# A change to a kernel

A Trainium2 kernel in Tile. Each change is traced through the code before it is run; then its result is given, and at the end why.

## The inputs

From the reference program:

~~~python
D_MODEL = 1024
BATCH = 1
SEQ = 512
DEPTH = 2
EXPAND = 2
D_MIX = EXPAND * D_MODEL
D_CONV = D_MIX // 2
D_RET = D_MIX - D_CONV
CONV_GROUPS = 8
CONV_K = 3
RET_HEADS = 8
RET_HEAD_DIM = D_RET // RET_HEADS
CHUNK = 128
ROPE_BASE = 10000.0
NORM_EPS = 1e-6
IN_COLS = 4 * D_CONV + 4 * D_RET
kernel_name = "hybrid_shortconv_retention_parallel_heads"
_drawn_inputs = setup_inputs
def setup_inputs(seed: int = 0) -> dict:
    key = jax.random.key(seed)
    kx, kp, kn1, kw1, kc, kw2, kn2 = jax.random.split(key, 7)
    x = jax.random.normal(kx, (BATCH, SEQ, D_MODEL), jnp.float32)
    offsets = jax.random.randint(kp, (BATCH, 1), 0, 1024, dtype=jnp.int32)
    positions = offsets + jnp.arange(SEQ, dtype=jnp.int32)[None, :]
    pre_norm = 1.0 + 0.05 * jax.random.normal(kn1, (DEPTH, D_MODEL), jnp.float32)
    w_in = jax.random.normal(kw1, (DEPTH, D_MODEL, IN_COLS), jnp.float32) * D_MODEL ** -0.5
    conv_w = jax.random.normal(kc, (DEPTH, CONV_K, D_CONV), jnp.float32) * CONV_K ** -0.5
    w_out = jax.random.normal(kw2, (DEPTH, D_MIX, D_MODEL), jnp.float32) * D_MIX ** -0.5
    post_norm = 1.0 + 0.05 * jax.random.normal(kn2, (DEPTH, D_MODEL), jnp.float32)
    return {"x": x, "positions": positions, "pre_norm": pre_norm, "w_in": w_in,
            "conv_w": conv_w, "w_out": w_out, "post_norm": post_norm}
def setup_inputs(seed=0):
    import zlib
    import numpy as np
    out = dict(_drawn_inputs(seed))
    spreads = {}
    factors = {}
    for name, (base, spread) in spreads.items():
        noise = np.random.default_rng([zlib.crc32(name.encode()), seed]).standard_normal(out[name].shape)
        drawn = base * np.exp(spread * noise) if base else spread * noise
        out[name] = __import__('jax').numpy.asarray(drawn.astype(out[name].dtype))
    for name, factor in factors.items():
        out[name] = (out[name] * factor).astype(out[name].dtype)
    return out
~~~

## The kernel

This version passes the check below. Parts that the changes do not touch are left out, as marked.

~~~python
from contextlib import ExitStack
import numpy as np
import concourse.bass as bass
from concourse import mybir
from concourse._compat import with_exitstack
F32 = mybir.dt.float32
F32R = mybir.dt.float32r
BF16 = mybir.dt.bfloat16
I32 = mybir.dt.int32
AF = mybir.ActivationFunctionType
ALU = mybir.AluOpType
P = 128
DEPTH = 2
SEQ = 512
D = 1024
NT = SEQ // P
NK = D // P
NKP = NK // 2
HEADS = 8
HD = 128
NPAIR = HEADS // 2
NCT = 8
NG = 16
NE = 16
NEP = NE // 2
EPS = 1e-6
NWARM = 10
def _two_pi_parts():
    rest = 2.0 * np.pi
    parts = []
    for bits in (8, 8, 8):
        e = np.floor(np.log2(abs(rest)))
        q = 2.0 ** (e - bits + 1)
        part = np.trunc(rest / q) * q
        parts.append(float(part))
        rest -= part
    parts.append(float(np.float32(rest)))
    return parts
INV_FREQ = "0000803fd7af5d3f11f93f3fe03d263f9af50f3fcf53f93e9be8d73e1bf8ba3e9be8a13e04358c3e23d4723eed47523e8718363e40b01d3e778d083ed67fec3dcdcccc3d7859b13d0d94993d4dfe843dc255663d3f76473d15ba2c3d4893153de386013dd254e03c4f43c23c8b39a83c39ad913c334d7c3cf27b5a3c11333d3c0ad7233c2de10d3cb0b9f53b15cad43b9c44b83bcc919f3b772e8a3b0e526f3b383e4f3b0f77333b0d691b3b6f94063b2815e93a5cd7c93a8ec9ae3a0e5c973a6f12833ae201633a8c94443a443b2a3a166a133aac4fff392517dd39d774bf3960cba53972928f3915a87839e453573953773a391679213972d40b39e22cf238"
C_INVF = 0
C_MASK = C_INVF + HD // 2
C_ID = C_MASK + P
C_VT = C_ID + P
C_EPS = C_VT + NT * HEADS
C_END = C_EPS + NT * HEADS
# ... lines 46 to 54 left out
    vt = np.exp(-lg[None, None, :] * tok[:, :, None]) * HD**-0.5
# ... lines 56 to 60 left out
def hybrid_trunk(ctx: ExitStack, tc, x, x_t, positions, pre_g, post_g, w_in, w_out, conv_w, consts, out):
    nc = tc.nc
    PSUM = bass.MemoryType.PSUM
    cpool = ctx.enter_context(tc.tile_pool(name="cpool", bufs=1))
    xpool = ctx.enter_context(tc.tile_pool(name="xpool", bufs=1))
    hpool = ctx.enter_context(tc.tile_pool(name="hpool", bufs=1))
    wpool = ctx.enter_context(tc.tile_pool(name="wpool", bufs=3))
    rpool = ctx.enter_context(tc.tile_pool(name="rpool", bufs=1))
    tpool = ctx.enter_context(tc.tile_pool(name="tpool", bufs=1))
    dpool = ctx.enter_context(tc.tile_pool(name="dpool", bufs=1, space=bass.MemoryType.DRAM))
    mm = ctx.enter_context(tc.tile_pool(name="mm", bufs=1, space=PSUM))
    aux = ctx.enter_context(tc.tile_pool(name="aux", bufs=2, space=PSUM))
    def split(dst_h, dst_l, src):
        nc.scalar.activation(out=dst_h, in_=src, func=AF.Copy)
        nc.vector.tensor_tensor(out=dst_l, in0=src, in1=dst_h.bitcast(F32), op=ALU.subtract)
    def split_scaled(dst_h, dst_l, src, scale):
        nc.scalar.activation(out=dst_h, in_=src, func=AF.Copy, scale=scale)
        nc.vector.scalar_tensor_tensor(
            out=dst_l, in0=src, scalar=scale, in1=dst_h.bitcast(F32), op0=ALU.mult, op1=ALU.subtract
        )
    AREAS = {0: dict(h="AB", s="CD", m="EF", o="CDAB"), 1: dict(h="EF", s="AB", m="CD", o="ABEF")}
    def area(tag, name, shape, dtype):
        return hpool.tile(shape, dtype, name=name, tag=tag)
    loads, entries, last_use = [], [], {}
    def load(src):
        loads.append(src)
        return len(loads) - 1
    def entry(name, ls, sums, src):
        i = len(entries)
        entries.append((ls, sums, src))
        for j in list(ls) + [a for t in sums for a in t if isinstance(a, int)] + [src]:
            last_use[j] = i
        return i
    FIRST = ("p2", "p1", "c0a", "c0b", "p6", "p7", "p5", "p4", "p3")
    OTHER = ("c0", "p1", "p7", "p6", "p2", "p5", "p4", "p3")
    def order_of(l, p):
        return FIRST if l and p == 0 else OTHER
    at = {}
# ... lines 99 to 159 left out
    NRAW = 9
    raws, ws = {}, {}
    def fetch(limit):
        done = len(ws) - 1
        while len(raws) < len(loads):
            j = len(raws)
            if first_use[j] > limit or (j >= NRAW and last_use[j - NRAW] > done):
                return
            raws[j] = wpool.tile([P, 2, 512], F32, name=f"raw{j}", tag="raw", bufs=NRAW)
            for kk in range(2) if j == 0 else (slice(0, 2),):
                if j < NKP:
                    ks = 2 * j + kk if j == 0 else slice(2 * j, 2 * j + 2)
                    nc.sync.dma_start(out=xT[:, ks, :], in_=x_t[j, :, kk, :])
                nc.sync.dma_start(out=raws[j][:, kk, :], in_=loads[j][:, kk, :])
    first_use = {}
    for i, (ls, _, _) in enumerate(entries):
# ... lines 176 to 178 left out
    def sums_to(n):
        while summed[0] <= min(n, len(entries) - 1):
            i = summed[0]
            for dst, a, op, b in entries[i][1]:
                nc.vector.tensor_tensor(out=raws[dst], in0=raws[a], in1=raws[b], op=getattr(ALU, op))
            summed[0] += 1
    def prepare(n):
        while len(ws) <= min(n, len(entries) - 1):
            i = len(ws)
            fetch(i + 1)
            sums_to(i + 1)
            wh = wpool.tile([P, 2, 512], F32R, name=f"wh{i}", tag="wh")
            wl = wpool.tile([P, 2, 512], F32R, name=f"wl{i}", tag="wl")
            if i < NKP:
                for kk in range(2):
                    k = 2 * i + kk
                    split_scaled(hTh0[:, k, :], hTl0[:, k, :], xT[:, k, :], pre_c[:, 0, k : k + 1])
                    if i == 0:
                        split(wh[:, kk, :], wl[:, kk, :], raws[0][:, kk, :])
            if i:
                split(wh, wl, raws[entries[i][2]])
            ws[i] = (wh, wl)
            fetch(i + 9)
    warm = cpool.tile([P, 1], F32, name="warm")
    nc.vector.memset(warm, 0.0)
    nc.scalar.activation(out=warm, in_=warm, func=AF.Silu)
    pre_c = cpool.tile([P, DEPTH, NK], F32, name="pre_c")
    nc.scalar.dma_start(out=pre_c, in_=pre_g)
    xT = area("E", "xT", [P, NK, SEQ], F32)
    hTh0 = area("A", "hTh0", [P, NK, SEQ], F32R)
    hTl0 = area("B", "hTl0", [P, NK, SEQ], F32R)
    fetch(3)
    zero = tpool.tile([P, D], BF16, name="zero", tag="junk")
    nc.vector.memset(zero[:, :512], 0.0)
    pz = aux.tile([P, 512], F32, name="pz", tag="aux")
    for i in range(NWARM):
        nc.tensor.matmul(out=pz, lhsT=zero[:, :P], rhs=zero[:, :512], start=True, stop=True)
    prepare(2)
    cst = cpool.tile([P, C_END], F32, name="cst")
    cw = cpool.tile([P, DEPTH, 3, NCT], F32, name="cw")
    pos_i = tpool.tile([P, NT], I32, name="pos_i", tag="pos")
    ident = cst[:, C_ID : C_ID + P]
    mask = cst[:, C_MASK : C_MASK + P]
    vtab = cst[:, C_VT : C_VT + NT * HEADS].rearrange("p (t h) -> p t h", h=HEADS)
    etab = cst[:, C_EPS : C_EPS + NT * HEADS].rearrange("p (t h) -> p t h", h=HEADS)
    mhalf = cpool.tile([P, 8], F32, name="mhalf")
    nc.vector.memset(mhalf, -0.5)
    cos_t = cpool.tile([P, NT, HD // 2], F32, name="cos_t")
    sin_t = cpool.tile([P, NT, 2, HD // 2], F32, name="sin_t")
    sx = [rpool.tile([P, NT], F32, name=f"sx{l}", tag="sx", bufs=2) for l in range(DEPTH)]
    xt = {}
    spill = [dpool.tile([P, D], F32, name=f"spill{t}") for t in range(NT)]
    def load_x(l, t):
        xt[t] = xpool.tile([P, D], F32, name=f"x_{l}_{t}", tag=f"x{t}")
        nc.sync.dma_start(out=xt[t], in_=x[t * P : (t + 1) * P, :] if l < 1 else spill[t])
    def load_rest():
        nc.sync.dma_start(out=cst, in_=consts)
        for t in range(NT):
            load_x(-1, t)
        nc.sync.dma_start(out=pos_i, in_=positions)
        nc.sync.dma_start(out=cw, in_=conv_w)
    def rotary_tables():
        pos = tpool.tile([P, NT], F32, name="pos", tag="posf")
        ang = tpool.tile([P, NT, HD // 2], F32, name="ang", tag="sz", padded_shape=[P, NT, P])
        nn = tpool.tile([P, NT, HD // 2], F32, name="nn", tag="acc", padded_shape=[P, NT, P])
        nc.vector.tensor_copy(out=pos, in_=pos_i)
        for t in range(NT):
            nc.vector.tensor_scalar(
                out=ang[:, t, :], in0=cst[:, C_INVF : C_INVF + HD // 2], scalar1=pos[:, t : t + 1], scalar2=None,
                op0=ALU.mult,
            )
        big = 1.5 * 2.0**23
        nc.vector.tensor_scalar(
            out=nn, in0=ang, scalar1=float(1.0 / (2.0 * np.pi)), scalar2=big, op0=ALU.mult, op1=ALU.add
        )
        nc.vector.tensor_scalar(out=nn, in0=nn, scalar1=big, scalar2=None, op0=ALU.subtract)
        for part in _two_pi_parts():
            nc.vector.scalar_tensor_tensor(
                out=ang, in0=nn, scalar=-part, in1=ang, op0=ALU.mult, op1=ALU.add
            )
        pi = 3.1415925
        nc.vector.tensor_scalar(out=ang, in0=ang, scalar1=pi, scalar2=-pi, op0=ALU.min, op1=ALU.max)
        nc.scalar.activation(out=sin_t[:, :, 1, :], in_=ang, func=AF.Sin)
        nc.scalar.activation(out=sin_t[:, :, 0, :], in_=sin_t[:, :, 1, :], func=AF.Copy, scale=-1.0)
        nc.scalar.activation(out=ang, in_=ang, func=AF.Abs)
        nc.vector.tensor_scalar(
            out=ang, in0=ang, scalar1=-1.0, scalar2=float(np.pi / 2), op0=ALU.mult, op1=ALU.add
        )
        nc.scalar.activation(out=cos_t, in_=ang, func=AF.Sin)
    def square_sum(l, t):
        junk = tpool.tile([P, D], BF16, name=f"jx_{l}_{t}", tag="junk", bufs=1)
        sq = nc.scalar.activation(out=junk, in_=xt[t], func=AF.Square, accum_out=sx[l][:, t : t + 1])
        if l:
            tc.keep_in_program_order(sq)
    def token_factors(l):
        vx = rpool.tile([P, NT], F32, name=f"vx{l}", tag="vx", bufs=1)
        rx = rpool.tile([P, NT], F32, name=f"rx{l}", tag="rx", bufs=1)
        r2 = rpool.tile([P, NT], F32, name=f"r2{l}", tag="r2", bufs=1)
        vt = rpool.tile([P, NT, HEADS], F32, name=f"vt{l}", tag="vt", bufs=1)
        et = rpool.tile([P, NT, HEADS], F32, name=f"et{l}", tag="et", bufs=1)
# ... lines 279 to 284 left out
    def factor_rows(l, rx):
        rb = tpool.tile([P, NT, P], F32, name=f"rb{l}", tag="u", bufs=1, padded_shape=[P, NT, P + 1])
        nc.vector.tensor_copy(out=rb, in_=rx.unsqueeze(2).to_broadcast([P, NT, P]))
        ps = aux.tile([P, SEQ], F32, name=f"psr{l}", tag="aux")
        for t in range(NT):
            nc.tensor.transpose(out=ps[:, t * P : (t + 1) * P], in_=rb[:, t, :], identity=ident)
        row = cpool.tile([P, SEQ], F32, name=f"row{l}", tag="row")
        row2 = cpool.tile([P, SEQ], F32, name=f"row2{l}", tag="row2")
        nc.scalar.activation(out=row, in_=ps, func=AF.Copy)
        nc.scalar.activation(out=row2, in_=ps, func=AF.Square)
        return row, row2
    def mm3(ps, ah, al, bh, bl, first, last, more=False):
        nc.tensor.matmul(out=ps, lhsT=ah, rhs=bh, start=first, stop=False, skip_group_check=more)
        nc.tensor.matmul(out=ps, lhsT=ah, rhs=bl, start=False, stop=False, skip_group_check=more)
        nc.tensor.matmul(out=ps, lhsT=al, rhs=bh, start=False, stop=last, skip_group_check=more)
    cursor = [0]
    banks = ["mm0", "mm1", "mm2"]
    def bank(name):
        tag = banks.pop(0)
        return tag, mm.tile([P, 2, 512], F32, name=name, tag=tag)
    def step_done(i):
        cursor[0] = i
        prepare(i + 2)
    def run_units(steps, targets, operands, hooks=None):
        base = cursor[0]
        n = 1 + max(u for us, _ in steps for u in us)
        pairs = [bank(f"mm{base}_{i}") for i in range(len(targets) // 2)]
        ps = {t: pairs[i // 2][1][:, i % 2, :] for i, t in enumerate(targets)}
        for i, (us, ts) in enumerate(steps):
            for t in ts or targets:
                for u in us:
                    wh, wl = ws[base + u]
                    for kk in range(2):
                        mm3(ps[t], *operands(t, 2 * u + kk, wh[:, kk, :], wl[:, kk, :]),
                            u == 0 and kk == 0, u == n - 1 and kk == 1)
            step_done(base + min([u for later, _ in steps[i + 1 :] for u in later], default=n))
            for fn in (hooks or {}).get(i, ()):
                fn()
        banks.extend(tag for tag, _ in pairs)
        return [ps[t] for t in targets]
    def conv_half(l, ps, half, base, hooks):
        s = slice(256 * half, 256 * half + 256)
        for u in range(NKP):
# ... lines 328 to 335 left out
            for fn in hooks.get(u, ()):
                fn()
    def singles(a, b):
        return tuple(((u,), None) for u in range(a, b))
    JOINT = (((0, 1), None),) + singles(2, NKP)
    def stationary_tokens(halves):
        def operands(t, e, wh, wl):
            s = slice(t * P, (t + 1) * P)
            ah, al = halves[e // 8]
            return ah[:, e % 8, s], al[:, e % 8, s], wh, wl
        return operands
    def stationary_weights(ah, al):
        def operands(m, k, wh, wl):
            s = slice(m * P, (m + 1) * P)
            return wh[:, s], wl[:, s], ah[:, k, :], al[:, k, :]
        return operands
    NSUM = {"p5": 0, "p7": 1, "p6": 2, "p3": 3}
    def block_sums(l, raw, Sh, Sl):
        def blk(i, j):
            return raw[:, 4 * (j - 1) : 4 * j, 256 * (i - 1) : 256 * i]
        def parts(f, src):
            split(Sh[:, f], Sl[:, f], src)
        nc.vector.tensor_tensor(out=blk(2, 2), in0=blk(2, 2), in1=blk(2, 1), op=ALU.subtract)
        nc.vector.tensor_tensor(out=blk(2, 1), in0=blk(2, 1), in1=blk(1, 1), op=ALU.subtract)
        parts(1, blk(2, 1))
        nc.vector.scalar_tensor_tensor(
            out=blk(1, 1), in0=blk(2, 2), scalar=-1.0, in1=blk(1, 1), op0=ALU.mult, op1=ALU.subtract
        )
        parts(2, blk(1, 1))
        parts(0, blk(2, 2))
        nc.vector.tensor_tensor(out=blk(1, 2), in0=blk(1, 1), in1=blk(1, 2), op=ALU.add)
        parts(3, blk(1, 2))
    def seven(l, p, hTh, hTl, Sh, Sl, hooks, factors, between=None):
        order = [o for o in order_of(l, p) if o != "c0"]
        early = order[0] == "p2"
        if early:
            tags = [banks.pop(0) for _ in range(3)]
            X, W, A = [mm.tile([P, 2, 512], F32, name=f"ps_{l}_{p}_{i}", tag=t) for i, t in enumerate(tags)]
            where = dict(p1=W, p6=W, p5=W, p3=W, p2=X)
        else:
            tags, pst = zip(*[bank(f"ps_{l}_{p}_{i}") for i in range(3)])
            W, X, Y = pst
            where = dict(p1=W, p6=W, p5=W, p3=W, p2=X, p7=Y, p4=Y)
        VZ, O = [], {}
        R = {}
        def operand(prod, k, t):
            s = slice(t * P, (t + 1) * P)
            if prod in NSUM:
                f = NSUM[prod]
                return Sh[:, f, k, s], Sl[:, f, k, s]
            k0, t0 = {"p1": (0, 0), "p2": (4, 0), "p4": (4, 2)}[prod]
            s = slice((t0 + t) * P, (t0 + t + 1) * P)
            return hTh[:, k0 + k, s], hTl[:, k0 + k, s]
        def copy(name, src, tag, **kw):
            r = rpool.tile([P, 2, 512], F32, name=f"{name}_{l}_{p}", tag=tag, **kw)
            nc.scalar.activation(out=r, in_=src, func=AF.Copy)
            return r
        def first_vz():
            VZ.append(xpool.tile([P, NT, 256], F32, name=f"v_{l}_{p}", tag="x0"))
            VZ.append(xpool.tile([P, NT, 256], F32, name=f"z_{l}_{p}", tag="x1"))
            take_vz(l, p, 0, R[1], *VZ, *factors())
        def behind(prod):
            if prod == "p1":
                R[1] = copy("r1", W, "qk", padded_shape=[P, 4, 512])
            elif prod == "p7":
                R[7] = copy("r7", where["p7"], "R", bufs=2)
            elif prod == "p6":
                R[2] = copy("r2", W, "R", bufs=2)
            if prod == ("p1" if early else "p2"):
                nc.vector.tensor_tensor(out=R[1], in0=X, in1=R[1], op=ALU.add)
            if prod == ("p7" if early else "p2"):
                first_vz()
            if prod == "p5":
                nc.vector.tensor_tensor(out=R[7], in0=W, in1=R[7], op=ALU.add)
                O[1] = rope(l, p, 1, R[7])
            elif prod == "p4":
                nc.vector.tensor_tensor(out=R[2], in0=where["p4"], in1=R[2], op=ALU.add)
                take_vz(l, p, 1, R[2], *VZ, *factors())
            elif prod == "p3":
                O[0] = rope(l, p, 0, W)
        for prod in order:
            base = at[l, p, prod]
            if prod == "c0a":
                A = A.rearrange("p a (b n) -> p (a b) n", b=2)
                conv_half(l, A, 0, base, {u: hooks.get((prod, u), ()) for u in range(NKP)})
                continue
            if prod == "c0b":
                B = mm.tile([P, 4, 256], F32, name=f"cb_{l}_{p}", tag=tags[0])
                conv_half(l, B, 1, base, {u: hooks.get((prod, u), ()) for u in range(NKP)})
                between((A, B))
                where["p7"] = where["p4"] = mm.tile([P, 2, 512], F32, name=f"psy_{l}_{p}", tag=tags[2])
                continue
            for u in range(2):
                wh, wl = ws[base + u]
                for t in range(2):
                    for kk in range(2):
                        k = 2 * u + kk
                        ah, al = operand(prod, k, t)
                        first = prod in ("p1", "p2", "p7") and k == 0
                        mm3(where[prod][:, t, :], ah, al, wh[:, kk, :], wl[:, kk, :], first, k == 3,
                            prod in ("p6", "p5", "p3", "p4"))
                step_done(base + u + 1)
                for fn in hooks.get((prod, u), ()):
                    fn()
            behind(prod)
        banks.extend((tags[0], tags[2], tags[1]) if early else (tags[1], tags[2], tags[0]))
        return *VZ, O
    def take_vz(l, p, half, src, V, Z, rx, vt):
        for i in range(2):
            t = 2 * half + i
            for h in range(2):
                s = slice(h * HD, (h + 1) * HD)
                nc.scalar.activation(
                    out=V[:, t, s], in_=src[:, i, s], func=AF.Copy, scale=vt[:, t, 2 * p + h : 2 * p + h + 1]
                )
            nc.scalar.activation(
                out=Z[:, t, :], in_=src[:, i, 256:512], func=AF.Silu, scale=rx[:, t : t + 1]
            )
    def rope(l, p, half, src):
        o = xpool.tile([P, 2, 512], F32, name=f"o_{l}_{p}_{half}", tag=f"x{2 + half}")
        H = HD // 2
        for i in range(2):
            t = 2 * half + i
            t1 = tpool.tile([P, 4, 2, H], F32, name=f"t1_{l}_{p}_{t}", tag="cc")
            t2 = tpool.tile([P, 4, 2, H], F32, name=f"t2_{l}_{p}_{t}", tag="sz")
            s4 = src[:, i, :].rearrange("p (g a d) -> p g a d", g=4, a=2)
            nc.vector.tensor_tensor(
                out=t1.rearrange("p g a d -> p (g a) d"), in0=s4.rearrange("p g a d -> p (g a) d"),
                in1=cos_t[:, t, :].unsqueeze(1).to_broadcast([P, 8, H]), op=ALU.mult,
            )
            for a in range(2):
                nc.vector.tensor_tensor(
                    out=t2[:, :, a, :], in0=s4[:, :, 1 - a, :],
                    in1=sin_t[:, t, a, :].unsqueeze(1).to_broadcast([P, 4, H]), op=ALU.mult,
                )
            nc.vector.tensor_tensor(
                out=o[:, i, :], in0=t1.rearrange("p g a d -> p (g a d)"),
                in1=t2.rearrange("p g a d -> p (g a d)"), op=ALU.add,
            )
        return o
    class Retention:
        def __init__(self, l, p, V, Z, O, et, m):
            self.l, self.p, self.V, self.Z, self.O = l, p, V, Z, O
            self.et, self.m = et, m
            self.tag = f"{l}_{p}"
            self.sT, self.S = [], [None]
            self.qkT = rpool.tile([P, 4, SEQ], F32, name=f"qkT_{self.tag}", tag="qk")
        def turn(self, t):
            ps = aux.tile([P, 4, P], F32, name=f"pt_{self.tag}_{t}", tag="aux")
            for j in range(4):
                nc.tensor.transpose(
                    out=ps[:, j, :], in_=self.O[t // 2][:, t % 2, j * P : (j + 1) * P], identity=ident
                )
            nc.scalar.activation(out=self.qkT[:, :, t * P : (t + 1) * P], in_=ps, func=AF.Copy)
        def scores(self, b):
            pss = aux.tile([P, 4, P], F32, name=f"pss_{self.tag}_{b}", tag="aux")
            for j in range(4):
                t, h = 2 * b + j // 2, j % 2
                s = slice(t * P, (t + 1) * P)
                nc.tensor.matmul(
                    out=pss[:, j, :], lhsT=self.qkT[:, 2 + h, s], rhs=self.qkT[:, h, s], start=True, stop=True
                )
            s = rpool.tile([P, 4, P], F32, name=f"sT_{self.tag}_{b}", tag="sT", bufs=2)
            nc.vector.tensor_tensor(
                out=s, in0=pss, in1=mask.unsqueeze(1).to_broadcast([P, 4, P]), op=ALU.mult
            )
            self.sT.append(s)
        def state(self, t):
            pk = aux.tile([P, 2, P], F32, name=f"pk_{self.tag}_{t}", tag="aux")
            for h in range(2):
                s = slice((2 + h) * P, (3 + h) * P)
                nc.tensor.matmul(
                    out=pk[:, h, :], lhsT=self.O[t // 2][:, t % 2, s],
                    rhs=self.V[:, t, h * HD : (h + 1) * HD], start=True, stop=True,
                )
            st = rpool.tile([P, 2, P], F32, name=f"S_{self.tag}_{t}", tag="S", bufs=3)
            if t == 0:
                nc.scalar.activation(out=st, in_=pk, func=AF.Copy)
            else:
                nc.vector.tensor_tensor(out=st, in0=pk, in1=self.S[t], op=ALU.add)
            self.S.append(st)
        def attend(self, b):
            p = self.p
            pa = aux.tile([P, 4, P], F32, name=f"pa_{self.tag}_{b}", tag="aux")
            ss = rpool.tile([P, 2, 2], F32, name=f"ssa_{self.tag}_{b}", tag="ss4", bufs=2)
            junk = tpool.tile([P, P], BF16, name=f"ja_{self.tag}_{b}", tag="junka", bufs=2)
            for j in range(4):
                t, h = 2 * b + j // 2, j % 2
                nc.tensor.matmul(
                    out=pa[:, j, :], lhsT=self.sT[b][:, j, :], rhs=self.V[:, t, h * HD : (h + 1) * HD],
                    start=True, stop=(t == 0),
                )
                if t:
                    nc.tensor.matmul(
                        out=pa[:, j, :], lhsT=self.qkT[:, h, t * P : (t + 1) * P], rhs=self.S[t][:, h, :],
                        start=False, stop=True,
                    )
            for j in range(4):
                nc.scalar.activation(
                    out=junk, in_=pa[:, j, :], func=AF.Square, accum_out=ss[:, j // 2, j % 2 : j % 2 + 1]
                )
            v = rpool.tile([P, 2, 2], F32, name=f"va_{self.tag}_{b}", tag="v4", bufs=2)
            r = rpool.tile([P, 4], F32, name=f"ra_{self.tag}_{b}", tag="r4", bufs=2)
            nc.vector.scalar_tensor_tensor(
                out=v, in0=ss, scalar=1.0 / HD, in1=self.et[:, 2 * b : 2 * b + 2, 2 * p : 2 * p + 2],
                op0=ALU.mult, op1=ALU.add,
            )
            nc.gpsimd.tensor_tensor(out=r, in0=v.rearrange("p a b -> p (a b)"), in1=mhalf[:, :4], op=ALU.pow)
            if b == 0:
                self.y = rpool.tile([P, 2, NT, P], F32, name=f"y_{self.tag}", tag="y", bufs=1)
            for tt in range(2):
                t = 2 * b + tt
                for h in range(2):
                    j = 2 * tt + h
                    nc.vector.scalar_tensor_tensor(
                        out=self.y[:, h, t, :], in0=pa[:, j, :], scalar=r[:, j : j + 1],
                        in1=self.Z[:, t, h * HD : (h + 1) * HD], op0=ALU.mult, op1=ALU.mult,
                    )
        def finish(self, a):
            e = 4 * self.p % 8
            yT = self.m[self.p // 2][:, e : e + 2, :].rearrange("p h (t j) -> p h t j", j=P)
            rows = slice(32 * a, 32 * a + 32)
            for b in range(4):
                cols = slice(32 * b, 32 * b + 32)
                nc.vector.transpose(out=yT[rows, :, :, cols], in_=self.y[cols, :, :, rows])
    def conv(l, ct, ps, row, row2, m):
        if len(ps) == 4:
            spans = [(slice(0, SEQ), ps)]
        else:
            spans = [(slice(256 * i, 256 * i + 256), [x[:, mt, :] for mt in range(4)]) for i, x in enumerate(ps)]
        cc = tpool.tile([P, SEQ], F32, name=f"cc_{l}_{ct}", tag="cc")
        u = tpool.tile([P, SEQ + 2], F32, name=f"u_{l}_{ct}", tag="u")
        sz = tpool.tile([P, SEQ], F32, name=f"sz_{l}_{ct}", tag="sz")
        acc = tpool.tile([P, SEQ], F32, name=f"acc_{l}_{ct}", tag="acc")
        pbr = tpool.tile([P, SEQ], F32, name=f"pb_{l}_{ct}", tag="pb")
        nc.gpsimd.memset(u[:, 0:2], 0.0)
        for s, (pc, px, pz, pb) in spans:
            nc.vector.tensor_tensor(out=cc[:, s], in0=pc, in1=row2[:, s], op=ALU.mult)
            nc.vector.tensor_tensor(out=u[:, s.start + 2 : s.stop + 2], in0=px, in1=cc[:, s], op=ALU.mult)
            nc.vector.tensor_tensor(out=sz[:, s], in0=pz, in1=row[:, s], op=ALU.mult)
            nc.vector.tensor_tensor(out=pbr[:, s], in0=pb, in1=row[:, s], op=ALU.mult)
        nc.scalar.activation(out=sz, in_=sz, func=AF.Silu)
        nc.vector.tensor_scalar(
            out=acc, in0=u[:, 0:SEQ], scalar1=cw[:, l, 0, ct : ct + 1], scalar2=None, op0=ALU.mult
        )
        for j in (1, 2):
            nc.vector.scalar_tensor_tensor(
                out=acc, in0=u[:, j : j + SEQ], scalar=cw[:, l, j, ct : ct + 1], in1=acc,
                op0=ALU.mult, op1=ALU.add,
            )
        nc.vector.tensor_tensor(out=acc, in0=acc, in1=pbr, op=ALU.mult)
        e = 4 * (ct // 2) + 2 + ct % 2
        nc.vector.tensor_tensor(out=m[e // 8][:, e % 8, :], in0=acc, in1=sz, op=ALU.mult)
    def first_half(l, t, ps, og, post):
        ss = rpool.tile([P, 1], F32, name=f"s0_{l}_{t}", tag="s0", bufs=4)
        v0 = rpool.tile([P, 1], F32, name=f"v0_{l}_{t}", tag="v0", bufs=4)
        junk = tpool.tile([P, 512], BF16, name=f"j0_{l}_{t}", tag="junk", padded_shape=[P, D])
        nc.scalar.activation(out=junk, in_=ps, func=AF.Square, accum_out=ss)
        nc.vector.tensor_tensor(out=og, in0=ps, in1=post[:, 0:512], op=ALU.mult)
        nc.vector.tensor_scalar(out=v0, in0=ss, scalar1=1.0 / D, scalar2=EPS, op0=ALU.mult, op1=ALU.add)
        return og, v0
    def second_half(l, t, ps, post, og0, v0):
        ss = rpool.tile([P, 1], F32, name=f"s1_{l}_{t}", tag="s1", bufs=4)
        v = rpool.tile([P, 1], F32, name=f"v1_{l}_{t}", tag="v1", bufs=4)
        r = rpool.tile([P, 1], F32, name=f"r1_{l}_{t}", tag="r1", bufs=4)
        og1 = rpool.tile([P, 512], F32, name=f"og1_{l}_{t}", tag="sT", bufs=2)
        junk = tpool.tile([P, 512], BF16, name=f"j1_{l}_{t}", tag="junk", padded_shape=[P, D])
# ... lines 603 to 613 left out
    def transposed(l, hTh, hTl, raw):
        def emit(t, half):
            ps = aux.tile([P, 4, P], F32, name=f"psx_{l}_{t}_{half}", tag="aux")
            for j in range(4):
                k = 4 * half + j
                nc.tensor.transpose(out=ps[:, j, :], in_=xt[t][:, k * P : (k + 1) * P], identity=ident)
            ks, s = slice(4 * half, 4 * half + 4), slice(t * P, (t + 1) * P)
            nc.vector.tensor_tensor(
                out=raw[:, ks, s], in0=ps, in1=pre_c[:, l, ks].unsqueeze(2).to_broadcast([P, 4, P]), op=ALU.mult
            )
            split(hTh[:, ks, s], hTl[:, ks, s], raw[:, ks, s])
        return emit
    def keep_x(t):
        nc.sync.dma_start(out=spill[t], in_=xt[t])
    hTh, hTl, raw = hTh0, hTl0, xT
    fac = {}
    def set_factors(l):
        fac["rx"], fac["vt"], fac["et"] = token_factors(l)
    def set_rows(l):
        fac["row"], fac["row2"] = factor_rows(l, fac["rx"])
    def raw_h():
        for k in range(NK):
            nc.scalar.activation(
                out=xT[:, k, :], in_=xT[:, k, :], func=AF.Copy, scale=pre_c[:, 0, k : k + 1]
            )
    for l in range(DEPTH):
        tags = AREAS[l]
        Sh = area(tags["s"][0], f"Sh{l}", [P, 4, 4, 256], F32R)
        Sl = area(tags["s"][1], f"Sl{l}", [P, 4, 4, 256], F32R)
        chans = stationary_weights(hTh, hTl)
        m = []
        done = None
        def mixed():
            if not m:
                m.extend(area(t, f"m{l}_{t}", [P, 8, SEQ], F32) for t in tags["m"])
            return m
        for p in range(NPAIR):
            hooks, between = {}, None
            if p == 0 and l == 0:
                ps = run_units(singles(0, NKP), range(4), chans, {
                    0: [load_rest],
                    1: [raw_h],
                    2: [lambda: block_sums(0, raw, Sh, Sl)],
                    3: [lambda t=t: square_sum(0, t) for t in range(NT)]
                    + [lambda: set_factors(0), lambda: set_rows(0), rotary_tables],
                })
            elif p == 0:
                hooks = {
                    ("p2", 0): [lambda: emit(2, 0), lambda: emit(3, 0)],
                    ("p2", 1): [lambda: emit(2, 1), lambda: emit(3, 1)],
                    ("p1", 1): [lambda: block_sums(1, raw, Sh, Sl)],
                    ("c0a", 0): [lambda t=t: square_sum(1, t) for t in (2, 3)] + [lambda: set_factors(1)],
                    ("c0a", 1): [lambda t=t: keep_x(t) for t in range(NT)],
                    ("c0b", 0): [lambda: set_rows(1)],
                }
                between = lambda ps: conv(1, 0, ps, fac["row"], fac["row2"], mixed())
            else:
                ps = run_units(JOINT, range(4), chans, {
                    0: [lambda: done.state(0), lambda: done.state(1), lambda: done.attend(0)],
                    1: [lambda: done.state(2), lambda: done.attend(1)],
                })
            if between is None:
                conv(l, 2 * p, ps, fac["row"], fac["row2"], mixed())
            V, Z, O = seven(l, p, hTh, hTl, Sh, Sl, hooks, lambda: (fac["rx"], fac["vt"]), between)
            ret = Retention(l, p, V, Z, O, fac["et"], m)
            hooks = {
                0: [lambda t=t: ret.turn(t) for t in (2, 3, 0, 1)],
                1: [lambda: ret.scores(0)],
                2: [lambda: ret.scores(1)],
            }
            if done:
                for i in range(2):
                    hooks[i] = hooks[i] + [lambda r=done, a=a: r.finish(a) for a in (2 * i, 2 * i + 1)]
            if p == NPAIR - 1:
                mh = [area(tags["o"][2 * i], f"mh{l}_{i}", [P, 8, SEQ], F32R) for i in range(1)]
                ml = [area(tags["o"][2 * i + 1], f"ml{l}_{i}", [P, 8, SEQ], F32R) for i in range(1)]
                def parts(i):
                    e = slice(2 * i % 8, 2 * i % 8 + 2)
                    split(mh[i // 4][:, e, :], ml[i // 4][:, e, :], m[i // 4][:, e, :])
                for i in range(1, 3):
                    hooks[i] = hooks[i] + [lambda i=i: parts(i - 1)]
            ps = run_units(JOINT, range(4), chans, hooks)
            conv(l, 2 * p + 1, ps, fac["row"], fac["row2"], m)
            done = ret
        last = l == DEPTH - 1
        mh.append(area(tags["o"][2], f"mh{l}_1", [P, 8, SEQ], F32R))
        ml.append(area(tags["o"][3], f"ml{l}_1", [P, 8, SEQ], F32R))
        mix = stationary_tokens(list(zip(mh, ml)))
        post = []
        def late_loads():
            post.append(rpool.tile([P, D], F32, name=f"post{l}", tag="y"))
            nc.sync.dma_start(out=post[0], in_=post_g[l : l + 1, :].to_broadcast([P, D]))
        hooks = {
            0: [lambda: parts(2), lambda: done.state(0), lambda: done.state(1), lambda: done.attend(0)],
            1: [lambda: parts(3), lambda: done.state(2), lambda: done.attend(1)]
            + [lambda t=t: load_x(l, t) for t in range(NT)],
            2: [lambda: parts(4), lambda: done.finish(0), lambda: done.finish(1)],
            3: [lambda: parts(5), lambda: done.finish(2), lambda: done.finish(3), late_loads],
            4: [lambda: parts(7), lambda: parts(6)],
        }
        ps = run_units(singles(0, NEP), range(NT), mix, hooks)
        post = post[0]
        og = rpool.tile([P, NT, 512], F32, name=f"og_{l}", tag="qk")
        half0 = [first_half(l, t, ps[t], og[:, t, :], post) for t in range(NT)]
        if last:
            ps = run_units(
                (((0, 1), None),) + singles(2, NEP - 2) + (((NEP - 2, NEP - 1), None),), range(NT), mix
            )
            for t in range(NT):
                second_half(l, t, ps[t], post, *half0[t])
        else:
            hTh = area(AREAS[l + 1]["h"][0], f"hTh{l + 1}", [P, NK, SEQ], F32R)
            hTl = area(AREAS[l + 1]["h"][1], f"hTl{l + 1}", [P, NK, SEQ], F32R)
# ... lines 727 to 729 left out
            def start_next():
                nonlocal raw, emit
                raw = area(tags["o"][0], f"raw{l + 1}", [P, NK, SEQ], F32)
                emit = transposed(l + 1, hTh, hTl, raw)
                emit(0, 0)
                emit(1, 0)
# ... lines 736 to 753 left out
        for ct in (h0, h1):
            groups.append([col(1, ct), col(2, ct), col(3, ct), col(0, ct)])
    cols = np.concatenate([np.concatenate(g) for g in groups])
    wi = np.asarray(w_in)[:, :, cols].reshape(DEPTH, NKP, 2, P, NG, 512)
    wi = np.ascontiguousarray(wi.transpose(0, 4, 1, 3, 2, 5))
    rows = []
# ... lines 760 to 762 left out
        for ct in (2 * p, 2 * p + 1):
# ... lines 764 to 766 left out
    cw = np.ascontiguousarray(np.asarray(conv_w).reshape(DEPTH, 3, NCT, P).transpose(3, 0, 1, 2))
# ... lines 768 to 781 left out
def kernel(**inputs):
# ... lines 783 to 787 left out
    args = [
        nc.dram_tensor(k, v.shape, mybir.dt.from_np(v.dtype), kind="ExternalInput").ap()
        for k, v in arrays.items()
    ]
    args.append(nc.dram_tensor("out_0", (SEQ, D), F32, kind="ExternalOutput").ap())
# ... lines 793 to 797 left out
~~~

## The check

Each version is built for the chip and then run in the instruction-level simulator with its race detector on. The run must end, and the outputs must be finite and agree with the reference within bounds. A version can fail by a data race, a semaphore race, a deadlock, NaN or inf, wrong values, a read of memory that it has not written, or a refusal by the build. The simulator fills memory that was never written with NaN and refuses most reads of bytes that still belong to an earlier tile. Tile gives a tile its slot at its first write; tiles of one tag take their slots in the order in which the code first writes them, while other ready work may be reordered; a deadlock over slots is found when the kernel is built.

## Change 1, to the kernel above

~~~diff
--- before.py
+++ after.py
@@ -198,7 +198,7 @@
             if i:
                 split(wh, wl, raws[entries[i][2]])
             ws[i] = (wh, wl)
-            fetch(i + 9)
+            fetch(i + (3 if i < 2 else 9))
     warm = cpool.tile([P, 1], F32, name="warm")
     nc.vector.memset(warm, 0.0)
     nc.scalar.activation(out=warm, in_=warm, func=AF.Silu)
@@ -232,9 +232,9 @@
         xt[t] = xpool.tile([P, D], F32, name=f"x_{l}_{t}", tag=f"x{t}")
         nc.sync.dma_start(out=xt[t], in_=x[t * P : (t + 1) * P, :] if l < 1 else spill[t])
     def load_rest():
-        nc.sync.dma_start(out=cst, in_=consts)
         for t in range(NT):
             load_x(-1, t)
+        nc.sync.dma_start(out=cst, in_=consts)
         nc.sync.dma_start(out=pos_i, in_=positions)
         nc.sync.dma_start(out=cw, in_=conv_w)
     def rotary_tables():
@@ -350,21 +350,25 @@
             return wh[:, s], wl[:, s], ah[:, k, :], al[:, k, :]
         return operands
     NSUM = {"p5": 0, "p7": 1, "p6": 2, "p3": 3}
-    def block_sums(l, raw, Sh, Sl):
+    def block_sums(raw, Sh, Sl):
         def blk(i, j):
             return raw[:, 4 * (j - 1) : 4 * j, 256 * (i - 1) : 256 * i]
         def parts(f, src):
-            split(Sh[:, f], Sl[:, f], src)
-        nc.vector.tensor_tensor(out=blk(2, 2), in0=blk(2, 2), in1=blk(2, 1), op=ALU.subtract)
-        nc.vector.tensor_tensor(out=blk(2, 1), in0=blk(2, 1), in1=blk(1, 1), op=ALU.subtract)
-        parts(1, blk(2, 1))
-        nc.vector.scalar_tensor_tensor(
-            out=blk(1, 1), in0=blk(2, 2), scalar=-1.0, in1=blk(1, 1), op0=ALU.mult, op1=ALU.subtract
+            return lambda: split(Sh[:, f], Sl[:, f], src)
+        def s1():
+            nc.vector.tensor_tensor(out=blk(2, 2), in0=blk(2, 2), in1=blk(2, 1), op=ALU.subtract)
+        def s3():
+            nc.vector.tensor_tensor(out=blk(2, 1), in0=blk(2, 1), in1=blk(1, 1), op=ALU.subtract)
+        def s2():
+            nc.vector.scalar_tensor_tensor(
+                out=blk(1, 1), in0=blk(2, 2), scalar=-1.0, in1=blk(1, 1), op0=ALU.mult, op1=ALU.subtract
+            )
+        def s4():
+            nc.vector.tensor_tensor(out=blk(1, 2), in0=blk(1, 1), in1=blk(1, 2), op=ALU.add)
+        return dict(
+            s1=s1, s2=s2, s3=s3, s4=s4, p1=parts(0, blk(2, 2)), p3=parts(1, blk(2, 1)),
+            p2=parts(2, blk(1, 1)), p4=parts(3, blk(1, 2)),
         )
-        parts(2, blk(1, 1))
-        parts(0, blk(2, 2))
-        nc.vector.tensor_tensor(out=blk(1, 2), in0=blk(1, 1), in1=blk(1, 2), op=ALU.add)
-        parts(3, blk(1, 2))
     def seven(l, p, hTh, hTl, Sh, Sl, hooks, factors, between=None):
         order = [o for o in order_of(l, p) if o != "c0"]
         early = order[0] == "p2"
@@ -374,7 +378,7 @@
             where = dict(p1=W, p6=W, p5=W, p3=W, p2=X)
         else:
             tags, pst = zip(*[bank(f"ps_{l}_{p}_{i}") for i in range(3)])
-            W, X, Y = pst
+            W, Y, X = pst
             where = dict(p1=W, p6=W, p5=W, p3=W, p2=X, p7=Y, p4=Y)
         VZ, O = [], {}
         R = {}
@@ -407,12 +411,13 @@
                 first_vz()
             if prod == "p5":
                 nc.vector.tensor_tensor(out=R[7], in0=W, in1=R[7], op=ALU.add)
-                O[1] = rope(l, p, 1, R[7])
             elif prod == "p4":
-                nc.vector.tensor_tensor(out=R[2], in0=where["p4"], in1=R[2], op=ALU.add)
+                R["end"] = nc.vector.tensor_tensor(out=R[2], in0=where["p4"], in1=R[2], op=ALU.add)
                 take_vz(l, p, 1, R[2], *VZ, *factors())
             elif prod == "p3":
                 O[0] = rope(l, p, 0, W)
+                with tc.issue_after(R["end"].ins):
+                    O[1] = rope(l, p, 1, R[7])
         for prod in order:
             base = at[l, p, prod]
             if prod == "c0a":
@@ -438,8 +443,8 @@
                 for fn in hooks.get((prod, u), ()):
                     fn()
             behind(prod)
-        banks.extend((tags[0], tags[2], tags[1]) if early else (tags[1], tags[2], tags[0]))
-        return *VZ, O
+        banks.extend((tags[0], tags[2], tags[1]) if early else (tags[2], tags[1], tags[0]))
+        return *VZ, O, R["end"]
     def take_vz(l, p, half, src, V, Z, rx, vt):
         for i in range(2):
             t = 2 * half + i
@@ -551,13 +556,15 @@
                         out=self.y[:, h, t, :], in0=pa[:, j, :], scalar=r[:, j : j + 1],
                         in1=self.Z[:, t, h * HD : (h + 1) * HD], op0=ALU.mult, op1=ALU.mult,
                     )
-        def finish(self, a):
-            e = 4 * self.p % 8
-            yT = self.m[self.p // 2][:, e : e + 2, :].rearrange("p h (t j) -> p h t j", j=P)
-            rows = slice(32 * a, 32 * a + 32)
-            for b in range(4):
-                cols = slice(32 * b, 32 * b + 32)
-                nc.vector.transpose(out=yT[rows, :, :, cols], in_=self.y[cols, :, :, rows])
+        def finish(self):
+            for h in range(2):
+                ps = aux.tile([P, NT, P], F32, name=f"py_{self.tag}_{h}", tag="aux")
+                for t in range(NT):
+                    nc.tensor.transpose(out=ps[:, t, :], in_=self.y[:, h, t, :], identity=ident)
+                nc.scalar.activation(
+                    out=self.m[self.p // 2][:, 4 * self.p % 8 + h, :].rearrange("p (t j) -> p t j", j=P),
+                    in_=ps, func=AF.Copy,
+                )
     def conv(l, ct, ps, row, row2, m):
         if len(ps) == 4:
             spans = [(slice(0, SEQ), ps)]
@@ -575,17 +582,19 @@
             nc.vector.tensor_tensor(out=sz[:, s], in0=pz, in1=row[:, s], op=ALU.mult)
             nc.vector.tensor_tensor(out=pbr[:, s], in0=pb, in1=row[:, s], op=ALU.mult)
         nc.scalar.activation(out=sz, in_=sz, func=AF.Silu)
-        nc.vector.tensor_scalar(
-            out=acc, in0=u[:, 0:SEQ], scalar1=cw[:, l, 0, ct : ct + 1], scalar2=None, op0=ALU.mult
-        )
-        for j in (1, 2):
-            nc.vector.scalar_tensor_tensor(
-                out=acc, in0=u[:, j : j + SEQ], scalar=cw[:, l, j, ct : ct + 1], in1=acc,
-                op0=ALU.mult, op1=ALU.add,
-            )
-        nc.vector.tensor_tensor(out=acc, in0=acc, in1=pbr, op=ALU.mult)
-        e = 4 * (ct // 2) + 2 + ct % 2
-        nc.vector.tensor_tensor(out=m[e // 8][:, e % 8, :], in0=acc, in1=sz, op=ALU.mult)
+        def rest():
+            nc.vector.tensor_scalar(
+                out=acc, in0=u[:, 0:SEQ], scalar1=cw[:, l, 0, ct : ct + 1], scalar2=None, op0=ALU.mult
+            )
+            for j in (1, 2):
+                nc.vector.scalar_tensor_tensor(
+                    out=acc, in0=u[:, j : j + SEQ], scalar=cw[:, l, j, ct : ct + 1], in1=acc,
+                    op0=ALU.mult, op1=ALU.add,
+                )
+            nc.vector.tensor_tensor(out=acc, in0=acc, in1=pbr, op=ALU.mult)
+            e = 4 * (ct // 2) + 2 + ct % 2
+            nc.vector.tensor_tensor(out=m[e // 8][:, e % 8, :], in0=acc, in1=sz, op=ALU.mult)
+        return rest
     def first_half(l, t, ps, og, post):
         ss = rpool.tile([P, 1], F32, name=f"s0_{l}_{t}", tag="s0", bufs=4)
         v0 = rpool.tile([P, 1], F32, name=f"v0_{l}_{t}", tag="v0", bufs=4)
@@ -633,9 +642,14 @@
         fac["row"], fac["row2"] = factor_rows(l, fac["rx"])
     def raw_h():
         for k in range(NK):
-            nc.scalar.activation(
-                out=xT[:, k, :], in_=xT[:, k, :], func=AF.Copy, scale=pre_c[:, 0, k : k + 1]
-            )
+            if k < 4:
+                nc.vector.tensor_scalar(
+                    out=xT[:, k, :], in0=xT[:, k, :], scalar1=pre_c[:, 0, k : k + 1], scalar2=None, op0=ALU.mult
+                )
+            else:
+                nc.scalar.activation(
+                    out=xT[:, k, :], in_=xT[:, k, :], func=AF.Copy, scale=pre_c[:, 0, k : k + 1]
+                )
     for l in range(DEPTH):
         tags = AREAS[l]
         Sh = area(tags["s"][0], f"Sh{l}", [P, 4, 4, 256], F32R)
@@ -649,51 +663,65 @@
             return m
         for p in range(NPAIR):
             hooks, between = {}, None
+            sums = block_sums(raw, Sh, Sl)
+            steps = (((0, 1), (0, 1)), ((0, 1), (2, 3))) + singles(2, NKP)
             if p == 0 and l == 0:
                 ps = run_units(singles(0, NKP), range(4), chans, {
                     0: [load_rest],
-                    1: [raw_h],
-                    2: [lambda: block_sums(0, raw, Sh, Sl)],
-                    3: [lambda t=t: square_sum(0, t) for t in range(NT)]
-                    + [lambda: set_factors(0), lambda: set_rows(0), rotary_tables],
+                    1: [lambda t=t: square_sum(0, t) for t in range(NT)] + [lambda: set_factors(0)],
+                    2: [raw_h, sums["s1"], sums["s3"]],
+                    3: [sums["s2"], sums["p3"]],
                 })
+                hooks = {
+                    ("p1", 0): [lambda: set_rows(0), lambda: rest.append(conv(0, 0, ps, fac["row"], fac["row2"], mixed()))],
+                    ("p1", 1): [sums["p2"]],
+                    ("p7", 0): [sums["p1"], sums["s4"]],
+                    ("p6", 0): [sums["p4"]],
+                    ("p2", 0): [rotary_tables],
+                }
+                rest = []
             elif p == 0:
                 hooks = {
                     ("p2", 0): [lambda: emit(2, 0), lambda: emit(3, 0)],
                     ("p2", 1): [lambda: emit(2, 1), lambda: emit(3, 1)],
-                    ("p1", 1): [lambda: block_sums(1, raw, Sh, Sl)],
-                    ("c0a", 0): [lambda t=t: square_sum(1, t) for t in (2, 3)] + [lambda: set_factors(1)],
-                    ("c0a", 1): [lambda t=t: keep_x(t) for t in range(NT)],
-                    ("c0b", 0): [lambda: set_rows(1)],
+                    ("c0a", 0): [sums["s1"]],
+                    ("c0a", 1): [sums["s3"]] + [lambda t=t: square_sum(1, t) for t in (2, 3)] + [lambda: set_factors(1)],
+                    ("c0a", 2): [sums["s2"]],
+                    ("c0a", 3): [sums["p2"]] + [lambda t=t: keep_x(t) for t in range(NT)],
+                    ("c0b", 0): [sums["p3"], lambda: set_rows(1)],
+                    ("c0b", 1): [sums["p1"]],
+                    ("c0b", 2): [sums["s4"]],
+                    ("c0b", 3): [sums["p4"]],
                 }
-                between = lambda ps: conv(1, 0, ps, fac["row"], fac["row2"], mixed())
+                rest = []
+                between = lambda ps: rest.append(conv(1, 0, ps, fac["row"], fac["row2"], mixed()))
             else:
-                ps = run_units(JOINT, range(4), chans, {
-                    0: [lambda: done.state(0), lambda: done.state(1), lambda: done.attend(0)],
-                    1: [lambda: done.state(2), lambda: done.attend(1)],
+                ps = run_units(steps, range(4), chans, {
+                    0: [lambda: done.scores(0), lambda: done.scores(1)],
+                    1: [lambda: done.state(0), lambda: done.state(1), lambda: done.attend(0)],
+                    2: [lambda: done.state(2), lambda: done.attend(1)],
                 })
-            if between is None:
-                conv(l, 2 * p, ps, fac["row"], fac["row2"], mixed())
-            V, Z, O = seven(l, p, hTh, hTl, Sh, Sl, hooks, lambda: (fac["rx"], fac["vt"]), between)
+                rest = [conv(l, 2 * p, ps, fac["row"], fac["row2"], mixed())]
+                prods = order_of(l, p)
+                hooks = {(prods[1], 1): [lambda: done.finish()]}
+            V, Z, O, end = seven(l, p, hTh, hTl, Sh, Sl, hooks, lambda: (fac["rx"], fac["vt"]), between)
+            with tc.issue_after(end.ins):
+                rest[0]()
             ret = Retention(l, p, V, Z, O, fac["et"], m)
             hooks = {
-                0: [lambda t=t: ret.turn(t) for t in (2, 3, 0, 1)],
-                1: [lambda: ret.scores(0)],
-                2: [lambda: ret.scores(1)],
+                1: [lambda: ret.turn(0), lambda: ret.turn(1)],
+                2: [lambda: ret.turn(2), lambda: ret.turn(3)],
             }
-            if done:
-                for i in range(2):
-                    hooks[i] = hooks[i] + [lambda r=done, a=a: r.finish(a) for a in (2 * i, 2 * i + 1)]
             if p == NPAIR - 1:
                 mh = [area(tags["o"][2 * i], f"mh{l}_{i}", [P, 8, SEQ], F32R) for i in range(1)]
                 ml = [area(tags["o"][2 * i + 1], f"ml{l}_{i}", [P, 8, SEQ], F32R) for i in range(1)]
                 def parts(i):
                     e = slice(2 * i % 8, 2 * i % 8 + 2)
                     split(mh[i // 4][:, e, :], ml[i // 4][:, e, :], m[i // 4][:, e, :])
-                for i in range(1, 3):
-                    hooks[i] = hooks[i] + [lambda i=i: parts(i - 1)]
+                hooks[0] = [lambda: parts(0)]
+                hooks[2] = hooks[2] + [lambda: parts(1)]
             ps = run_units(JOINT, range(4), chans, hooks)
-            conv(l, 2 * p + 1, ps, fac["row"], fac["row2"], m)
+            conv(l, 2 * p + 1, ps, fac["row"], fac["row2"], m)()
             done = ret
         last = l == DEPTH - 1
         mh.append(area(tags["o"][2], f"mh{l}_1", [P, 8, SEQ], F32R))
@@ -704,11 +732,11 @@
             post.append(rpool.tile([P, D], F32, name=f"post{l}", tag="y"))
             nc.sync.dma_start(out=post[0], in_=post_g[l : l + 1, :].to_broadcast([P, D]))
         hooks = {
-            0: [lambda: parts(2), lambda: done.state(0), lambda: done.state(1), lambda: done.attend(0)],
-            1: [lambda: parts(3), lambda: done.state(2), lambda: done.attend(1)]
+            0: [lambda: parts(2), lambda: done.scores(0), lambda: done.scores(1)],
+            1: [lambda: parts(3), lambda: done.state(0), lambda: done.state(1), lambda: done.attend(0)],
+            2: [lambda: parts(4), lambda: done.state(2), lambda: done.attend(1)]
             + [lambda t=t: load_x(l, t) for t in range(NT)],
-            2: [lambda: parts(4), lambda: done.finish(0), lambda: done.finish(1)],
-            3: [lambda: parts(5), lambda: done.finish(2), lambda: done.finish(3), late_loads],
+            3: [lambda: parts(5), lambda: done.finish(), late_loads],
             4: [lambda: parts(7), lambda: parts(6)],
         }
         ps = run_units(singles(0, NEP), range(NT), mix, hooks)
~~~

### Trace

1. The diff in order.
- `prepare`: `fetch(i + 9)` becomes 3 for i < 2; tag `raw`.
- `load_rest`: the `cst` load moves behind the `x` loads.
- `block_sums` returns closures s1..s4 and p1..p4 over `raw`, `Sh`, `Sl`.
- `seven`: `W, Y, X = pst`; `rope(…,1,…)` moves into p3 under `issue_after(R["end"].ins)`; new bank return order; extra return value.
- `finish`: PE transposes through `aux`, ScalarE copies to `m`.
- `conv`: the tap chain on `acc` and the product with `sz` become a returned `rest`.
- `raw_h`: k < 4 on VectorE.
- Main loop: hooks respread; `rotary_tables` goes from hook 3 of the first `run_units` to ("p2", 0) of `seven`; `conv(0, 0)` goes to ("p1", 0); `rest[0]()` runs after `seven`; scores are delayed into the next pair.

2. Fetch. For i = 0 the limit is 3 and for i = 1 it is 4, while each `prepare` calls `fetch(i + 1)` before its split. Entry i is therefore always loaded before `raws[...]` is read; only prefetch depth shrinks. Nothing breaks.

3. `cst` order. First readers now: `set_factors(0)` in hook 1 (its body is partly left out) and later `factor_rows` through `ident`. `load_rest` in hook 0 writes `cst` ahead of both in code, so Tile's dependency holds.

4. Block sums. Do the products get their sums in time? For l = 0: s1 and s3 in hook 2, s2 and p3 in hook 3. `NSUM` sends p7 to f = 1, written by closure p3 before `seven`. p6 needs f = 2, written at ("p1", 1). p5 needs f = 0, at ("p7", 0). Product p3 needs f = 3, at ("p6", 0). s3 reads blk(1,1) before s2 overwrites it; s4 comes after s2. For l = 1, f = 2 is written at c0a 3, and the others in c0b 0, 1 and 3, ahead of p6. `raw` is passed as an argument, after `start_next` has rebound it. Values hold. The operands remain SBUF.

5. Banks. With pair 0, `run_units` pops mm0 and mm1 and leaves mm2, mm0, mm1. `W, Y, X` become mm2, mm0, mm1. `conv(0, 0)` at ("p1", 0) still reads mm0 and mm1 through `ps`. p1 writes only W = mm2; p7's first write to mm0 comes later in the code than the conv reads, and a slot is taken at first write. So the slot order covers the delayed reads: p7 waits for conv's PSUM readers of mm0, and those need `row2` from `set_rows(0)`, which is coded just before.

6. `finish`. `aux` tile [P, NT, P] fp32 is 2048 bytes, one bank; transposes are fp32 with `start` handled as in `turn`. ScalarE may read PSUM, and the output is SBUF `m` at e + h, the same columns as before. `y` is fully written by both `attend` calls, which sit earlier. Legal.

7. Retention order. `done.scores`, `state`, `attend` run in the next pair's `run_units`; that precedes `R[1]` taking tag `qk`, new V and Z taking x0 and x1, and new O taking x2 and x3. The joint steps (0,1)×targets (0,1), then (2,3), call `step_done(base + 0)` and then +2; `wh` tags have three buffers, and u = 0, 1 remain live through both. No fault.

8. Deferred conv. `tpool` has `bufs=1`, so tags `cc`, `u`, `sz`, `acc`, `pb` have one slot each. Conv's first part writes `cc`, `u`, `sz`, `pbr`. `acc` is not written there: its first write is `nc.vector.tensor_scalar(out=acc, …)` inside `rest`. `sz`'s last reader is `in0=acc, in1=sz` at the end of `rest`. What takes `sz` or `acc` between the two parts?

9. For p > 0: `rope` takes `t1` (tag `cc`) and `t2` (tag `sz`), coded before `rest[0]()`. `cc` is free after the `u` product. `t2` must wait for the last op of `rest`. Does `rest` need rope? It needs `u`, `pbr`, `cw`, `sz`, slot `acc`, the slot of the `m` tile it writes and the NoSync edge to `end`, p4's add. `end` needs p4's matmuls and R[2] only. No other tile of tag `acc` comes between. The scheduler can put `rest` ahead of rope's `t2`, so no cycle is visible. The deferred O[1] rope also only follows `end`.

10. For l = 0, p = 0 the order is p1, p7, p6, p2, p5, p4, p3. At ("p1", 0) conv(0, 0) writes `sz`. At ("p2", 0) `rotary_tables` runs, with `ang` on `tag="sz"` and `nn` on `tag="acc"`. At the end `rest[0]()` writes conv's `acc`.

11. Follow the slots.
- `ang`'s first write (`out=ang[:, t, :]`) needs the single `sz` slot, held by conv(0, 0)'s `sz` until its last reader, the final product in `rest`.
- That product reads `acc`, whose first write is also in `rest`.
- Tag `acc` has one slot, and tiles of a tag are first written in code order: `nn` (in `rotary_tables`) comes before conv's `acc`.
- `nn`'s first write is `nc.vector.tensor_scalar(out=nn, in0=ang, …)`, which reads `ang`.

So ang → release of `sz` → `acc` → slot after `nn` → `nn` → `ang`.

12. Could an escape exist? Reordering ready work does not help, because none of the four is ready. `padded_shape=[P, NT, P]` gives the same 2048 bytes as `sz`, and neither tile asks for extra buffers. `conv(0,0)` must come before `rotary_tables`, as hook p1 precedes p2. In the earlier version the tables came in hook 3, before conv, and conv was whole, so neither overlap arose. The hooks are printed; the left-out lines of `seven` are none of the hook calls for this branch. The cycle stands.

13. `rest = []` is bound after the hooks dictionary, but the lambda runs inside `seven`, so the name resolves. VectorE's `raw_h` with a [P, 1] fp32 scalar is legal SBUF work, in place with exact overlap.

14. Weighing: no data race or wrong value surfaced; the slot cycle among `sz`, `acc`, `ang` and `nn` is independent of schedule and is found when the kernel is built. Forecast: the build should report a deadlock over slots in the first pair of layer 0.

Verdict before the run: it deadlocks (chance of passing: 4 in 100).

### Result

The version deadlocked.

~~~text
DeadlockException: Deadlock detected!
Tile u_0_1_849 (needed by I-853, InstMemset from kernel.py::578) is waiting for a slot of tag 'u' of pool 'tpool' (bufs=1); all of that tag's slots are held by u_0_0_371.
Tile ang_501 (needed by I-504, InstTensorScalarPtr from kernel.py::246) is waiting for a slot of tag 'sz' of pool 'tpool' (bufs=1); all of that tag's slots are held by sz_0_0_372.
Tile mm22_0_864 (needed by I-866, InstMatmult from kernel.py::297) is waiting for a slot of tag 'mm2' of pool 'mm' (bufs=1); all of that tag's slots are held by ps_0_0_0_335.
Tile mm22_1_865 (needed by I-904, InstMatmult from kernel.py::297) is waiting for a slot of tag 'mm1' of pool 'mm' (bufs=1); all of that tag's slots are held by mm18_0_702.
Tile wh25_928 (needed by I-930, InstActivation from kernel.py::74) is waiting for a slot of tag 'wh' of pool 'wpool' (bufs=3); all of that tag's slots are held by wh22_758, wh23_788, wh24_830.
Tile raw30_1085 (needed by I-1086, InstDMACopy from kernel.py::173) is waiting for a slot of tag 'raw' of pool 'wpool' (bufs=9); all of that tag's slots are held by raw21_588, raw22_607, raw23_625, raw24_650, raw25_668, raw26_756, raw27_762, raw28_792, raw29_834.
If the tiles on a line above must be live at the same time, raise bufs= for their tag or give some of them another tag.
  line 821, in kernel: with tile.TileContext(nc) as tc:
~~~

## Trying a fix

Step 11 found this fault: ang_501, waiting for tag sz held by sz_0_0_372, is its link from `ang` to `sz`. `u_0_1_849` waits behind u_0_0_371, whose last reads stand in `rest`. Tag `cc` is free after conv's `u` product, so `ang` belongs there.

~~~diff
--- before.py
+++ after.py
@@ -240,5 +240,5 @@
     def rotary_tables():
         pos = tpool.tile([P, NT], F32, name="pos", tag="posf")
-        ang = tpool.tile([P, NT, HD // 2], F32, name="ang", tag="sz", padded_shape=[P, NT, P])
+        ang = tpool.tile([P, NT, HD // 2], F32, name="ang", tag="cc", padded_shape=[P, NT, P])
         nn = tpool.tile([P, NT, HD // 2], F32, name="nn", tag="acc", padded_shape=[P, NT, P])
         nc.vector.tensor_copy(out=pos, in_=pos_i)
~~~

With `ang` on `cc`, the tables wait only for conv's early products, `nn` can leave `acc`, and `rest` can then release `acc`, `sz` and `u`. All `cc` tiles take 2048 bytes, so space does not grow. The first rope's `t1` follows `ang`, and its `t2` waits for `rest`, which waits for `end` and not for rope. A second fault hidden in the later pairs or in layer 1 remains the main risk. Chance of passing: 84 in 100.

The patched version passed the check.

The run confirms that moving `ang` alone to `cc` cures the fault for the check; the patched version was not run on a chip. The whole change stays. The first rope's `t1` now takes its slot after `ang`'s last read, but its multiply had to follow that read already: the read is the activation that writes `cos_t`, which the multiply takes as input. "the tables wait only for conv's early products" is too narrow: `ang` also reads `cst` and `pos`. Coding `rotary_tables` before `conv(0, 0, …)` would mend it too, untested.

## Why change 1 failed

The deciding rule is Tile's settled slot order: a tile takes its slot at its first write, and tiles of one tag are first written in code order. The leg from `nn` to conv's `acc` follows from that rule and the printed lines. Before the change the same tags were safe, because `rotary_tables` ran in hook 3, before a conv that was whole.

On a chip. The build stops while the instructions are being ordered, so no program exists and nothing reaches a chip.

The trace in hindsight. The forecast was right. Step 11 decided it. The message confirms the `ang`/`sz` link and leaves the `acc` link unprinted.

Step 9 is false in "The deferred O[1] rope also only follows `end`": it also reads `R[7]`, `cos_t` and `sin_t`, and its `t2` needs the `sz` slot that `rest` releases. Step 7's "that precedes" covers only pairs with a successor; the last pair's work runs in the `mix` hooks.

Step 4's rebinding of `raw` rests on a left-out call of `start_next`, and step 3 on a partly hidden `token_factors`. Step 12 speaks of left-out lines of `seven`, but `seven` is printed whole; the left-out lines before it belong to `conv_half`.

The failed build said nothing of the values in steps 4 to 7. The patched version keeps those lines and passed, so its outputs agree with the reference within the check's bounds.

To carry over. When a function's tail is deferred in a kernel with one-slot tags, list the tiles the tail still reads or first writes, and find the tiles coded between the two parts that take those tags. A cycle arises where such a tile waits for a slot that the tail frees while the tail, through data or slot order, waits for that tile. Sharing a tag with the tail is not enough: rope's `t2` waits for `rest`, but `rest` does not wait for rope.
